# A change to a kernel

A Trainium2 kernel in raw Bass. Each change is traced through the code before it is run; then its result is given, and at the end why.

## The inputs

From the reference program:

~~~python
D_MODEL = 1024
BATCH = 1
SEQ = 256
DEPTH = 1
CHUNK = 64
CONV_CH = D_MODEL
CONV_K = 31
D_INNER = 2 * D_MODEL
HEAD_DIM = 64
N_HEADS = D_INNER // HEAD_DIM
N_GROUPS = 8
HEADS_PER_GROUP = N_HEADS // N_GROUPS
D_STATE = 128
SSM_CONV_K = 4
XBC_CH = D_INNER + 2 * N_GROUPS * D_STATE
FFN_HIDDEN = ((8 * D_MODEL // 3 + 255) // 256) * 256
RMS_EPS = 1e-6
LN_EPS = 1e-5
OFF_Z = 2 * CONV_CH
OFF_XBC = OFF_Z + D_INNER
OFF_DT = OFF_XBC + XBC_CH
OFF_GATE = OFF_DT + N_HEADS
IN_COLS = OFF_GATE + 2 * D_MODEL
LRU_HEADS = 16
LRU_HEAD_DIM = 64
D_LRU = LRU_HEADS * LRU_HEAD_DIM
SC_GROUPS = 8
SC_GROUP_DIM = 64
D_SC = SC_GROUPS * SC_GROUP_DIM
D_MIX = D_LRU + D_SC
D_IN = 2 * D_LRU + 3 * D_SC
LRU_CONV_WIDTH = 4
SC_CONV_WIDTH = 3
RG_C = 8.0
D_FF = 3 * D_MODEL
FFN_CONV_WIDTH = 3
EPS = 1e-6
_drawn_inputs = setup_inputs
def setup_inputs(seed=0):
    out = dict(first_inputs(seed))
    for name, value in second_inputs(seed + 1).items():
        if name != "x":
            out[name + "_2"] = value
    return out
def setup_inputs(seed=0):
    import zlib
    import numpy as np
    out = dict(_drawn_inputs(seed))
    spreads = {}
    factors = {'gate_b': 8.0,
     'glu_b': 4.783,
     'conv_ln_b': 5.726,
     'conv_pw_b': 3.452,
     'ssm_conv_b': 2.689,
     'norm1_g_2': 5.926,
     'lru_conv_b_2': 27.568,
     'lru_ba_2': 64.0,
     'lru_bx_2': 64.0,
     'norm2_g_2': 46.376,
     'final_g_2': 7.493}
    for name, (base, spread) in spreads.items():
        noise = np.random.default_rng([zlib.crc32(name.encode()), seed]).standard_normal(out[name].shape)
        drawn = base * np.exp(spread * noise) if base else spread * noise
        out[name] = jnp.asarray(drawn.astype(out[name].dtype))
    for name, factor in factors.items():
        out[name] = (out[name] * factor).astype(out[name].dtype)
    return out
~~~

## The kernel

This version passes the check below. Parts that the changes do not touch are left out, as marked.

~~~python
from contextlib import ExitStack
import numpy as np
import concourse.bass as bass
from concourse import mybir
F32 = mybir.dt.float32
F32R = mybir.dt.float32r
ALU = mybir.AluOpType
ACT = mybir.ActivationFunctionType
P = 128
T = 256
D = 1024
KD = D // P
TT = T // P
PIECE = 8 * P
RING = 8
LEAD = 6
# ... lines 17 to 20 left out
PAD = CONV_K - 1
# ... lines 22 to 28 left out
KF = FFN // P
D_LRU = 1024
D_SC = 512
KSC = D_SC // P
# ... lines 33 to 35 left out
KF2 = FFN2 // P
FFN_K = 3
RMS_EPS = 1e-6
# ... lines 39 to 57 left out
OUT2 = LRUG0 + KD
UP2 = OUT2 + KD + KSC
# ... lines 60 to 101 left out
def split_order(p, turn=0):
    return sum(q not in NATIVE for q in range(p)) + 1 + (6 if p < GATES0 else 8) * turn
STAGED_FFN1 = KD
class Count:
    def __init__(self, sem):
        self.sem, self.n, self.turn = sem, 0, None
    def value(self):
        return self.n if self.turn is None else self.n + self.per * self.turn
    def up(self, instruction):
        instruction.then_inc(self.sem, 1)
# ... lines 112 to 118 left out
def hybrid_kernel(nc, x_in, weights, params_in, w_dt, lru_w, consts, out):
    cs_dram = nc.dram_tensor("cs_dram", [HEADS + HPG, T], F32).ap()
    stack = ExitStack()
    with stack:
        def sb(name, shape, dt=F32, scope=stack):
            return scope.enter_context(nc.sbuf_tensor(name, shape, dt))
        def sem(name):
            return stack.enter_context(nc.semaphore(name))
# ... lines 127 to 130 left out
        h_hi = sb("h_hi", [P, KD, T], F32R)
        h_lo = sb("h_lo", [P, KD, T], F32R)
# ... lines 133 to 139 left out
        scale = sb("scale", [P, TT])
# ... lines 141 to 155 left out
        sq_wide = sb("sq_wide", [P, KD, PAD + T])
        m_wide = sb("m_wide", [P, KD, T])
# ... lines 158 to 178 left out
        hid_hi = sb("hid_hi", [P, KF2, T], F32R, s4)
        hid_lo = sb("hid_lo", [P, KF2, T], F32R, s4)
# ... lines 181 to 192 left out
        xp, rg = sq_wide, m_wide
        def staging(k):
            return (stage if k % 4 < 2 else stage2)[:, k % 2, :]
        rs, rs2 = mean[:, :], sq_sum[:, 1, :]
        A = [stack.enter_context(nc.psum_tensor(f"A{i}", [P, 512], F32)) for i in range(4)]
        B = stack.enter_context(nc.psum_tensor("B", [P, 4, 512], F32))
        sums = A[3][:, 0:TT]
        rstd = A[3][:, T:2 * T]
        def acc_out(m):
            return B[:, m % 4, (m // 4) * T:(m // 4 + 1) * T]
        def down1_done(m):
            return DOWN1 + 2 * KD + (DOWN1_REST * m + DOWN1_REST - 1) // 8 + 1
        def ends_piece(m):
            return (DOWN1_REST * m + DOWN1_REST) % 8 == 0
        def outputs_ended(m):
            return sum(not ends_piece(q) for q in range(m + 1))
        def out2_done(m):
            return OUT2 + KSC + m + 1
        def down2_done(m):
            return DOWN2 + 2 * KD + m + 1
# ... lines 213 to 219 stand in the diff
        LRU_BANKS = [A[n][:, 0:T] for n in range(3)] + [B[:, n, 0:T] for n in range(4)] + [A[3][:, 0:T]]
        SC_BANKS = [A[0][:, 0:T]] + [B[:, n, 0:T] for n in range(4)] + [A[3][:, 0:T]]
        GATE_BANKS = [A[n][:, 0:T] for n in (1, 2, 0, 3)]
        def block_bank(c):
            return A[1 + c % 2]
        def sc_bank(n):
            return SC_BANKS[n % 6]
        loaded = [sem(f"loaded{i}") for i in range(RING)]
        x_loaded = [sem("x_loaded0"), sem("x_loaded1")]
        const_loaded, wdt_loaded = sem("const_loaded"), sem("wdt_loaded")
        gain_loaded, gained, first_scaled = sem("gain_loaded"), sem("gained"), sem("first_scaled")
        par_loaded, first_scale = sem("par_loaded"), sem("first_scale")
        first_half = sem("first_half")
        hi_ready, lo_ready, pieces_done = sem("hi_ready"), sem("lo_ready"), sem("pieces_done")
        constants_written = sem("constants_written")
        squares_ready, sums_ready, squares_summed = sem("squares_ready"), sem("sums_ready"), sem("squares_summed")
        mean_ready, scale_ready, rstd_ready = sem("mean_ready"), sem("scale_ready"), sem("rstd_ready")
        staged, stage_hi, operand_ready = sem("staged"), sem("stage_hi"), sem("operand_ready")
        act_steps, dve_steps, pool_steps = sem("act_steps"), sem("dve_steps"), sem("pool_steps")
        dt_raw_ready, dt_raw_used, cs_ready, tok_psum, scale_read = (
            sem("dt_raw_ready"), sem("dt_raw_used"), sem("cs_ready"), sem("tok_psum"), sem("scale_read"))
        gates_ready, rs_ready, rs2_ready, scaled = sem("gates_ready"), sem("rs_ready"), sem("rs2_ready"), sem("scaled")
        dt_parts_ready, dt_scaled, stack_ready, dt_exp = (
            sem("dt_parts_ready"), sem("dt_scaled"), sem("stack_ready"), sem("dt_exp"))
        cs_stored, csrow_loaded = sem("cs_stored"), sem("csrow_loaded")
        gate_ready, pairs_drained, drained = sem("gate_ready"), sem("pairs_drained"), sem("drained")
        conv_ready, silu_ready = sem("conv_ready"), sem("silu_ready")
        cb_ready, cb_used, xt_ready, xdt_ready = sem("cb_ready"), sem("cb_used"), sem("xt_ready"), sem("xdt_ready")
        dec_ready, m_ready, y_ready, yz_ready = sem("dec_ready"), sem("m_ready"), sem("y_ready"), sem("yz_ready")
        ysq_ready, first_tap = sem("ysq_ready"), sem("first_tap")
        conv_operand_ready, mixed_ready = sem("conv_operand_ready"), sem("mixed_ready")
        m_copied = sem("m_copied")
        conv_high, conv_low = sem("conv_high"), sem("conv_low")
        conv_sum_ready, centred, conv_norm, mix_drained = (
            sem("conv_sum_ready"), sem("centred"), sem("conv_norm"), sem("mix_drained"))
        x_new, lru_w_loaded, c_ready, sp_exp = sem("x_new"), sem("lru_w_loaded"), sem("c_ready"), sem("sp_exp")
        copied, xp_ready, bd_ready, bd_drained, a_ready, m2_ready, mult_ready, gelu_ready = (
            sem("copied"), sem("xp_ready"), sem("bd_ready"), sem("bd_drained"), sem("a_ready"), sem("m2_ready"),
            sem("mult_ready"), sem("gelu_ready"))
        sc_copied, tap_ready, conv2_ready = sem("sc_copied"), sem("tap_ready"), sem("conv2_ready")
        lru_tap, sc_ready, lru_ready = sem("lru_tap"), sem("sc_ready"), sem("lru_ready")
# ... lines 261 to 266 stand in the diff
            return par[:, AT[name] + c:AT[name] + c + n]
        def dcol(name, c):
            return par[:, bass.ds(c + AT[name], 1)]
        block = stack.enter_context(nc.Block())
        @block.sync
        def _(sp_):
            for half_x in range(2):
                ks = slice(half_x * KD // 2, (half_x + 1) * KD // 2)
                sp_.dma_start(x[:, ks, :], x_in[:, ks, :]).then_inc(x_loaded[half_x], 16)
            for half_w in range(2):
                at = slice(half_w * PIECE // 2, (half_w + 1) * PIECE // 2)
                sp_.dma_start(raw[:, 0, at], weights[0, :, 0, at]).then_inc(first_half if half_w == 0 else loaded[0], 16)
            for p, src in enumerate(stream_order()):
                if p == 0:
                    assert src == 0
                    continue
                s = p % RING
                if p >= RING:
                    if p - RING in NATIVE:
                        sp_.wait_ge(pieces_done, p - RING + 1)
                    else:
                        sp_.wait_ge(lo_ready, split_order(p - RING))
                sp_.dma_start(raw[:, s, :], weights[src // 2, :, src % 2, :]).then_inc(loaded[s], 16)
# ... lines 290 to 293 left out
            for c in range(0, DVE_OUT, 2):
                sp_.wait_ge(out_ready, c // 2 + 1)
                sp_.dma_start(out[:, c:c + 2, :], m_wide[:, c:c + 2, :]).then_inc(stored, 16)
            sp_.wait_ge(stored, 16 * (DVE_OUT // 2 + KD - DVE_OUT))
        @block.gpsimd
        def _(pool):
# ... lines 300 to 305 left out
            def rsqrt(n):
                pool.wait_ge(mean_ready, n)
                nc.gpsimd.tensor_tensor(scale[:, :], moment[:, :], half[:, :], ALU.pow).then_inc(scale_ready, 1)
# ... lines 309 to 318 left out
            for c in range(DVE_OUT, KD):
                pool.wait_ge(weighted, c + 1)
                nc.gpsimd.tensor_tensor(m_wide[:, c, :], m_wide[:, c, :], rs, ALU.mult).then_inc(pool_out, 1)
        @block.tensor
        def _(pe):
            mm = nc.tensor.matmul
            def tile(slot, j, hi, lo, dst, first, last, free=False):
                wh = w_hi[:, slot, j * P:(j + 1) * P]
                wl = w_lo[:, slot, j * P:(j + 1) * P]
                mm(dst, wh, lo, start=first, stop=False, skip_group_check=free)
                mm(dst, wh, hi, start=False, stop=False, skip_group_check=free)
                return mm(dst, wl, hi, start=False, stop=last, skip_group_check=free)
            def native_loaded(p, turn=0):
                pe.wait_ge(loaded[p % RING], 16 * (p // RING + 1) + 16 * turn)
            def native_piece(p, dst, operand, ready=None):
                native_loaded(p)
                for k in range(KD):
                    if ready is not None:
                        pe.wait_ge(ready, k + 1)
                    ins = mm(dst, raw[:, p % RING, k * P:(k + 1) * P], operand[:, k, :], start=k == 0, stop=k == KD - 1)
                ins.then_inc(pieces_done, 1)
            def chunk_piece(p, turn, dst, hi, lo, operand=None):
                pe.wait_ge(lo_ready, split_order(p, turn))
                for k in range(KD):
                    if operand is not None:
                        pe.wait_ge(operand_ready, operand + k + 1)
                    ins = tile(p % RING, k, hi[:, k, :], lo[:, k, :], dst, k == 0, k == KD - 1)
                ins.then_inc(pieces_done, 1)
            def clear_accumulators():
                for b in range(4):
                    mm(B[:, b, 0:TT], zero[:, :].bitcast(F32), zero[:, 0:TT].bitcast(F32), start=True, stop=False,
                       skip_group_check=True)
            def two_pieces(p, bank0, bank1, hi, lo, ready, n):
                pe.wait_ge(lo_ready, split_order(p + 1))
                for k in range(KD):
                    pe.wait_ge(ready, n + k + 1)
                    for j, bank in enumerate((bank0, bank1)):
# ... lines 356 to 362 stand in the diff
                for t in range(TT):
                    mm(norm_bank[:, t:t + 1], sq_sum[:, 0, t * P:(t + 1) * P], ones[:, 0:1], start=False, stop=False,
                       skip_group_check=True)
                for c in (KD - 2, KD - 1):
                    pe.wait_ge(squares_ready, squares_n + c + 1)
                    for t in range(TT):
# ... lines 369 to 374 stand in the diff
            def scaled_four(p, operand, summed_n, norm_n, banks, norm_bank):
                pe.wait_ge(lo_ready, split_order(p + 3))
                for k in range(KD):
                    pe.wait_ge(operand_ready, operand + k + 1)
                    for j in range(4):
                        ins = tile((p + j) % RING, k, h_hi[:, k, :], h_lo[:, k, :], banks[j], k == 0, k == KD - 1)
                        if k == KD - 1:
                            ins.then_inc(pieces_done, 1)
                summed_squares(summed_n, norm_bank)
                chunk_piece(p + 4, 0, banks[4], h_hi, h_lo)
                spread_scale(norm_n, norm_bank)
                chunk_piece(p + 5, 0, banks[5], h_hi, h_lo)
            def summed_squares(n, bank=A[3]):
                pe.wait_ge(squares_summed, n)
                for t in range(TT):
                    ins = mm(bank[:, t:t + 1], sq_sum[:, 0, t * P:(t + 1) * P], ones[:, 0:1], start=True, stop=True)
                ins.then_inc(sums_ready, 1)
            def spread_scale(n, bank=A[3]):
                pe.wait_ge(scale_ready, n)
                for t in range(TT):
                    ins = mm(bank[:, T + t * P:T + (t + 1) * P], scale[:, t:t + 1].to_broadcast([P, P]), ident, start=True,
                             stop=True)
                ins.then_inc(rstd_ready, 1)
# ... lines 398 to 410 left out
            ins.then_inc(pieces_done, 1)
# ... lines 412 to 420 left out
            ins.then_inc(pieces_done, 1)
# ... lines 422 to 426 left out
            for c in range(1, KD):
                for j in range(2):
                    if c >= 2:
                        pe.wait_ge(pairs_drained, c - 1)
# ... lines 431 to 435 left out
                    if p == GLU0 + 5:
                        pe.wait_ge(stack_ready, 1)
                        pe.wait_ge(dt_scaled, 1)
                        mm(B[0:HEADS, 1, 0:T], stack_of[:, :], dt_parts, start=True, stop=True).then_inc(dt_raw_ready, 1)
            def step_transposes():
                pe.wait_ge(cs_ready, 1)
                pe.wait_ge(pairs_drained, KD)
# ... lines 443 to 449 left out
            def single(p, o, turn=0, g=0):
                if o >= 3:
                    pe.wait_ge(drained, o - 2 + 6 * g)
                else:
                    pe.wait_ge(pairs_drained, KD - 1 if o < 2 else KD)
# ... lines 455 to 462 left out
            def cb(g):
# ... lines 464 to 466 left out
                mm(A[3][:, T:T + P], gb[:, 0, P:T], gb[:, 1, P:T], start=True, stop=True).then_inc(cb_ready, 1)
# ... lines 468 to 550 left out
            pe.wait_ge(rs_ready, 1)
# ... lines 552 to 561 left out
            def down_turns(p, turns, operand):
                with pe.Fori(0, turns) as i:
                    for m in range(KD):
                        pe.wait_ge(lo_ready, split_order(p + m, i))
                        if m == 0:
                            pe.wait_ge(operand_ready, i * 8 + (operand + 8))
# ... lines 568 to 571 left out
                        ins.then_inc(pieces_done, 1)
# ... lines 573 to 576 left out
            for n in range(DOWN1_REST * KD):
                p = DOWN1 + 2 * KD + n // 8
                m, k = n // DOWN1_REST, n % DOWN1_REST
                if n % 8 == 0:
                    pe.wait_ge(lo_ready, split_order(p))
                if m == 0:
                    pe.wait_ge(operand_ready, done1 + 2 * KD + k + 1)
# ... lines 584 to 587 left out
                if n % 8 == 7:
                    ins.then_inc(pieces_done, 1)
# ... lines 590 to 592 left out
            ops = done1 + KF
# ... lines 594 to 603 left out
            pe.wait_ge(rs_ready, 2)
# ... lines 605 to 628 left out
            ops += KD
            for n in range(KSC * KD):
                p = OUT2 + n // 8
# ... lines 632 to 636 left out
                ins = mm(acc_out(m), raw[:, p % RING, n % 8 * P:(n % 8 + 1) * P], sc[:, k, :], start=False, stop=False,
                         skip_group_check=True)
                if n % 8 == 7:
                    ins.then_inc(pieces_done, 1)
            for m in range(KD):
                p = OUT2 + KSC + m
                pe.wait_ge(lo_ready, split_order(p))
                if m >= 4:
                    pe.wait_ge(x_new, 2 * KD + m - 3)
                for k in range(KD):
                    if m == 0:
                        pe.wait_ge(operand_ready, ops + k + 1)
# ... lines 649 to 666 stand in the diff
                p = DOWN2 + 2 * KD + m
                pe.wait_ge(lo_ready, split_order(p))
                if m == 0:
                    pe.wait_ge(operand_ready, ops + KD + KF2)
                if m >= 4:
                    pe.wait_ge(x_new, 3 * KD + m - 3)
                for k in range(8):
                    ins = tile(p % RING, k, hid_hi[:, 2 * KD + k, :], hid_lo[:, 2 * KD + k, :], acc_out(m), False, False,
                               True)
                ins.then_inc(pieces_done, 1)
            spread_residual(8, 16, 7 * KD, A[2][:, :], 0)
            for t in range(TT):
                ins = mm(pool_rstd[:, t * P:(t + 1) * P], scale[:, t:t + 1].to_broadcast([P, P]), ident, start=True, stop=True)
            ins.then_inc(rstd_ready, 1)
        @block.scalar
        def _(act):
            F = nc.scalar.activation
            own = Count(act_steps)
            def split_hi(p, turn=0):
                if p >= PIECES or p in NATIVE:
                    return
                s = p % RING
                act.wait_ge(loaded[s], 16 * (p // RING + 1) + 16 * turn)
                if p >= RING:
                    act.wait_ge(pieces_done, p + 1 - RING + 8 * turn)
                F(w_hi[:, s, :], raw[:, s, :], ACT.Copy).then_inc(hi_ready, 1)
            def split_stage(n, dst, turn=0, per=0):
                act.wait_ge(staged, n + 1 + per * turn)
                F(dst, stage[:, n % 2, :], ACT.Copy).then_inc(stage_hi, 1)
            act.dma_start(par[:, 0:EARLY_PAR], params_in[:, 0:EARLY_PAR]).then_inc(gain_loaded, 16)
            for c in range(KD):
                act.wait_ge(x_loaded[c // (KD // 2)], 16)
                F(acc[:, c, :], x[:, c, :], ACT.Square).then_inc(squares_ready, 1)
            for k in range(KD):
                act.wait_ge(staged, k + 1)
                F(h_hi[:, k, :], hf[:, k, :], ACT.Copy).then_inc(stage_hi, 1)
            act.wait_ge(rstd_ready, 1)
            F(rs, up1_rstd, ACT.Copy).then_inc(first_scale, 1)
# ... lines 705 to 708 left out
            for c in range(KD):
# ... lines 710 to 712 left out
                else:
                    split_hi(p + LEAD - 1)
                    act.wait_ge(pieces_done, p + 1)
                if c >= 2:
                    act.wait_ge(pairs_drained, c - 1)
                F(stage2[:, c % 2, :], A[2 * (c % 2)][:, 0:T] if c else stage2[:, 0, :], ACT.Sigmoid,
                  bias=col("glu_b", KD + c)).then_inc(gate_ready, 1)
# ... lines 720 to 722 left out
                if c == 2:
# ... lines 724 to 729 left out
                    F(dtw[0:HEADS, 5, :], dtw[0:HEADS, 4, :], ACT.Exp, scale=-1.0).then_inc(dt_exp, 1)
# ... lines 731 to 736 left out
            def load_csrow(g):
                at = slice(g * HPG, (g + 1) * HPG) if isinstance(g, int) else bass.ds(g * HPG, HPG)
                src = cs_dram[at, :]
                act.dma_start(csrow[:, :, :], src.partition_broadcast(P)).then_inc(csrow_loaded, 16)
            def drain_input(s, o, p, turn):
                act.wait_ge(pieces_done, p + 1 + 8 * turn)
                if s < 4:
                    F(ubuf[:, s, SSM_K - 1:], ring(o), ACT.Copy).then_inc(drained, 1)
# ... lines 745 to 748 left out
            def first_taps(g):
                act.wait_ge(drained, drained_by(g, 3))
                dyn = not isinstance(g, int)
                for j in range(4):
# ... lines 753 to 755 left out
                    F(gb[:, j, :], ubuf[:, j, SSM_K - 1:], ACT.Identity, scale=w, bias=b).then_inc(first_tap, 1)
# ... lines 757 to 846 left out
            for n in range(2 * KD - EARLY):
# ... lines 848 to 858 left out
                if n == 10:
                    for c in range(KD):
                        act.wait_ge(centred, c + 1)
                        F(v[:, c, 0:T], acc[:, c, :], ACT.Square).then_inc(squares_ready, 1)
# ... lines 863 to 866 left out
            def mixed_high(m):
                act.wait_ge(mixed_ready, m + 1)
                F(h_hi[:, m, :], mixed[:, m, :], ACT.Copy).then_inc(stage_hi, 1)
# ... lines 870 to 875 left out
            def copy_and_square(src, dst_copy, dst_square):
                F(dst_square, src, ACT.Square).then_inc(squares_ready, 1)
                F(dst_copy, src, ACT.Copy).then_inc(m_copied, 1)
            for m in range(KD):
                split_hi(MIX0 + m + LEAD)
                act.wait_ge(pieces_done, MIX0 + m + 1)
                copy_and_square(A[(72 + m) % 3][:, 0:T], m_wide[:, m, :], sq_wide[:, m, 0:T])
            def residual_squares(n, first=0, end=0):
                for c in range(KD):
                    for p in splits_before(c, out2_done, first, end - 1):
                        split_hi(p + LEAD)
                    act.wait_ge(x_new, n + c + 1)
                    F(sq_wide[:, c, 0:T], x[:, c, :], ACT.Square).then_inc(squares_ready, 1)
                for p in range(max(end - 1, 0), end):
                    split_hi(p + LEAD)
            def scaled_operand(n, gain, norm_n, scale_of_token, ahead):
                for c in range(KD):
                    act.wait_ge(x_new, n + c + 1)
                    F(h_hi[:, c, :], x[:, c, :], ACT.Identity, scale=col(gain, c)).then_inc(stage_hi, 1)
                    F(sq_wide[:, c, 0:T], x[:, c, :], ACT.Square).then_inc(squares_ready, 1)
                for p in ahead:
                    split_hi(p)
                act.wait_ge(rstd_ready, norm_n)
                F(rs, scale_of_token, ACT.Copy).then_inc(rs_ready, 1)
            scaled_operand(0, "ffn_pre_g", 12, up1_rstd, range(UP1 + LEAD, UP1 + UP_LEAD))
            def ffn_pair(p, turn, n, dst):
# ... lines 902 to 905 left out
                F(dst, stage[:, (p // 2) % 2, :], ACT.Copy).then_inc(stage_hi, 1)
# ... lines 907 to 919 left out
            F(sp[:, 1, :], sp[:, 0, :], ACT.Exp, scale=-1.0).then_inc(sp_exp, 1)
            for m in range(KD):
                for p in splits_before(m, down1_done, DOWN1 + UP_LEAD - LEAD, LRUX0):
                    split_hi(p + LEAD)
                if ends_piece(m):
                    act.wait_ge(pieces_done, down1_done(m))
# ... lines 926 to 930 left out
            def lru_first_tap(c):
                act.wait_ge(copied, c + 1)
                F(xp[:, c, 0:T], u2[:, c % 2, LRU_K - 1:], ACT.Identity, scale=col("lru_conv_w_2", c * LRU_K + LRU_K - 1),
                  bias=col("lru_conv_b_2", c)).then_inc(lru_tap, 1)
            def lru_gates(c):
                act.wait_ge(bd_ready, c + 1)
                F(rg[:, c, :], block_bank(c)[:, 0:T], ACT.Sigmoid, bias=col("lru_ba_2", c)).then_inc(act_steps, 1)
                own.n += 1
                F(ig[:, c, :], block_bank(c)[:, T:2 * T], ACT.Sigmoid, bias=col("lru_bx_2", c)).then_inc(bd_drained, 1)
# ... lines 940 to 944 left out
            for n in range(3 * KSC):
                if SC0 + n + LRU_LEAD < OUT2:
                    split_hi(SC0 + n + LRU_LEAD)
                if n in (2, 3):
                    lru_gates(KD - 4 + n)
                if 4 <= n < 8:
                    act.wait_ge(c_ready, 1)
                    act.wait_ge(bd_drained, KD)
                    for c in range(2 * n - 8, 2 * n - 6):
                        own.up(F(a_t[:, c, :], rg[:, c, :], ACT.Exp, scale=sp[:, 7, c:c + 1]))
                        own.up(F(th[:, c, :], rg[:, c, :], ACT.Tanh, scale=sp[:, 7, c:c + 1]))
                if n == 7:
                    act.wait_ge(act_steps, own.n)
                    F(rg[:, :, :], a_t[:, :, :], ACT.Square).then_inc(a_ready, 1)
            act.wait_ge(m2_ready, 1)
            F(th[:, :, :], th[:, :, :], ACT.Sqrt, scale=-1.0).then_inc(mult_ready, 1)
            for c in range(KD):
                act.wait_ge(scaled, KF + c + 1)
                F(stage2[:, c % 2, :], stage2[:, c % 2, :], ACT.Gelu_apprx_tanh).then_inc(gelu_ready, 1)
            for p in range(OUT2 + KSC, OUT2 + LEAD):
                split_hi(p)
            act.wait_ge(pieces_done, OUT2)
# ... lines 967 to 977 stand in the diff
                F(hid_hi[:, at, :].rearrange("p a t -> p (a t)"), stage[:, b, :], ACT.Copy).then_inc(stage_hi, 1)
# ... lines 979 to 1003 stand in the diff
            gelu2(KF2 - 1, 1)
            hid2_high(KF2 - 1, 1)
            staged_n += KF2
            for p in range(DOWN2, PIECES):
                split_hi(p + LEAD)
            for c in range(KD):
                act.wait_ge(x_new, 3 * KD + c + 1)
                F(sq_wide[:, c, 0:T], x[:, c, :], ACT.Square).then_inc(squares_ready, 1)
                F(m_wide[:, c, :], x[:, c, :], ACT.Identity, scale=col("final_g_2", c)).then_inc(weighted, 1)
            act.wait_ge(rstd_ready, 17)
            F(rs, pool_rstd, ACT.Copy).then_inc(last_scale, 1)
            for c in range(DVE_OUT, KD):
                act.wait_ge(pool_out, c - DVE_OUT + 1)
                act.dma_start(out[:, c, :], m_wide[:, c, :]).then_inc(stored, 16)
        @block.vector
        def _(dve):
# ... lines 1020 to 1023 left out
            def split_lo(p, turn=0):
                if p >= PIECES or p in NATIVE:
                    return
                s = p % RING
                dve.wait_ge(hi_ready, split_order(p, turn))
                V.tensor_tensor(w_lo[:, s, :], raw[:, s, :], w_hi[:, s, :].bitcast(F32), ALU.subtract).then_inc(lo_ready, 1)
            def operand_low(n, src, hi, lo):
                dve.wait_ge(stage_hi, n + 1)
                V.tensor_tensor(lo, src, hi.bitcast(F32), ALU.subtract).then_inc(operand_ready, 1)
            def moment_of(n, count, eps, src=sums):
                dve.wait_ge(sums_ready, n)
                return V.tensor_scalar(moment[:, :], src, 1.0 / count, eps, ALU.mult, ALU.add)
# ... lines 1036 to 1064 left out
            def add_square(src, n0, c):
# ... lines 1066 to 1068 left out
                dve.wait_ge(squares_ready, n0 + c + 1)
# ... lines 1070 to 1082 left out
            for c in range(KD):
                dve.wait_ge(x_loaded[c // (KD // 2)], 16)
                V.tensor_scalar(v[:, c, PAD:], x[:, c, :], col("mix_pre_g", c), None, ALU.mult).then_inc(gained, 1)
            sum_squares(acc, 0)
            moment_of(1, D, RMS_EPS, up1_sums).then_inc(mean_ready, 1)
# ... lines 1088 to 1095 left out
            V.tensor_tensor(stage2[:, 0, :], A[0][:, 0:T], rs, ALU.mult).then_inc(first_scaled, 1)
            first_value = own.up(V.tensor_tensor(v[:, 0, PAD:], A[1][:, 0:T], rs, ALU.mult))
            V.tensor_tensor(dt_parts, B[:, 0, 0:T], rs, ALU.mult).then_inc(dt_scaled, 1)
# ... lines 1099 to 1101 left out
            def glu_product(c):
                p = GLU0 + 2 * c
                dve.wait_ge(pieces_done, p + 2)
# ... lines 1105 to 1160 left out
            def conv_inputs(g, js):
# ... lines 1162 to 1166 left out
                for k in range(SSM_K - 1):
                    for j in js:
                        src = ubuf[:, j, k:k + T]
# ... lines 1170 to 1281 left out
            V.tensor_copy(tok[:, :, :], A[3][:, 0:5 * HEADS].rearrange("p (a b) -> p a b", a=5)).then_inc(scale_read, 1)
# ... lines 1283 to 1316 left out
            for c in range(KD):
                V.tensor_tensor(acc[:, c, :], acc[:, c, :], mean[:, :], ALU.subtract).then_inc(centred, 1)
            sum_squares(v, KD)
            split_lo(PW0 + 3)
            moment_of(11, D, LN_EPS).then_inc(mean_ready, 1)
            split_lo(PW0 + 4)
            dve.wait_ge(rstd_ready, 10)
            for c in range(KD + 2):
# ... lines 1325 to 1327 left out
                if c >= 2:
                    dve.wait_ge(conv_high, c - 1)
                    V.tensor_tensor(conv_lo[:, c - 2, :], acc[:, c - 2, :], conv_hi[:, c - 2, :].bitcast(F32),
                                    ALU.subtract).then_inc(conv_low, 1)
            split_lo(PW0 + 5)
            dve.wait_ge(pieces_done, PW0)
# ... lines 1334 to 1336 left out
            hi_n = KD
            for m in range(KD + 2):
                if m < KD:
                    dve.wait_ge(pieces_done, PW0 + m + 1)
# ... lines 1341 to 1350 left out
                if m < KD:
                    split_lo(PW0 + m + LEAD)
                if m >= 2:
                    operand_low(hi_n + m - 2, mixed[:, m - 2, :], h_hi[:, m - 2, :], h_lo[:, m - 2, :])
            hi_n += KD
            def residual_scaled(sums_n, norm_n, gain, next_gain, hi_n, copied_n, sums, rstd):
                moment_of(sums_n, D, RMS_EPS, sums).then_inc(mean_ready, 1)
                dve.wait_ge(rstd_ready, norm_n)
                last = []
                for c in range(KD + 2):
                    if c < KD:
                        dve.wait_ge(m_copied, copied_n + c + 1)
                        last.append(own.up(V.scalar_tensor_tensor(m_wide[:, c, :], m_wide[:, c, :], col(gain, c),
                                                                  rstd, ALU.mult, ALU.mult)))
                    for k in (0,) if c == 0 else range(max(c - 1, 1), min(c, KD)):
                        after(last[k])
                        V.tensor_tensor(x[:, k, :], x[:, k, :], m_wide[:, k, :], ALU.add).then_inc(x_new, 1)
                    if c >= 2:
                        dve.wait_ge(stage_hi, hi_n + c - 1)
# ... lines 1370 to 1377 stand in the diff
                        operand_low(hi_n + k - 2, staging(k - 2), h_hi[:, k - 2, :], h_lo[:, k - 2, :])
                    if k < KD:
                        if k >= 4:
# ... lines 1381 to 1387 stand in the diff
                    add_square(sq_wide, 2 * KD, c)
                if c == KD - 3:
                    add_squares_up()
            residual_scaled(12, 11, "mix_post_g", "ffn_pre_g", hi_n, 0, up1_sums, up1_rstd)
            sum_squares(sq_wide, 3 * KD)
            for p in range(UP1 + LEAD, UP1 + UP_LEAD):
                split_lo(p)
            moment_of(13, D, RMS_EPS, up1_sums).then_inc(mean_ready, 1)
            hi_n += KD
            def lru_rates():
                dve.wait_ge(sp_exp, 1)
                log1p_first(sp[:, 1, :], sp[:, 2, :], sp[:, 3, :], sp[:, 4, :], sp[:, 5, :])
                log1p_powers(sp[:, 3, :], sp[:, 5, :], (13, 11, 9, 7, 5, 3))
                log1p_last(sp[:, 2, :], sp[:, 3, :], sp[:, 6, :])
                n = own.up(V.tensor_scalar(sp[:, 2, :], col("lru_lambda_2", 0, KD), -1.0, 0.0, ALU.mult, ALU.max))
# ... lines 1403 to 1406 left out
            def ffn_pair(p, turn, pair, hi, lo):
                b = (p // 2) % 2
                banks = UP1_BANKS[(p - UP1) % 8:(p - UP1) % 8 + 2]
                dve.wait_ge(pieces_done, p + 1 + 8 * turn)
                dve.wait_ge(staged, pair + (STAGED_FFN1 - 1))
                V.tensor_tensor(stage2[:, b, :], banks[0], rs, ALU.mult).then_inc(scaled, 1)
                split_lo(p + UP_LEAD, turn)
                dve.wait_ge(pieces_done, p + 2 + 8 * turn)
                dve.wait_ge(operand_ready, pair + (hi_n - 1))
# ... lines 1416 to 1420 left out
                dve.wait_ge(stage_hi, pair + (hi_n + 1))
                V.tensor_tensor(lo, stage[:, b, :], hi.bitcast(F32), ALU.subtract).then_inc(operand_ready, 1)
            dve.wait_ge(rs_ready, 1)
# ... lines 1424 to 1449 left out
            moment_of(15, D, RMS_EPS).then_inc(mean_ready, 1)
# ... lines 1451 to 1454 left out
            dve.wait_ge(rs_ready, 2)
            def lru_input(c):
                dve.wait_ge(pieces_done, LRUX0 + c + 1)
                if c >= 2:
                    dve.wait_ge(xp_ready, c - 1)
                V.tensor_tensor(u2[:, c % 2, LRU_K - 1:], LRU_BANKS[c], rs, ALU.mult).then_inc(copied, 1)
# ... lines 1461 to 1484 left out
            for n_ in range(3 * KSC):
                k, j = n_ // 3, n_ % 3
                if j == 0:
                    dve.wait_ge(pieces_done, SC0 + n_ + 1)
# ... lines 1489 to 1493 left out
                if j == 1:
                    dve.wait_ge(sc_copied, k + 1)
                    dve.wait_ge(pieces_done, SC0 + n_ + 1)
# ... lines 1497 to 1512 left out
                if j == 2:
                    dve.wait_ge(pieces_done, SC0 + n_ + 1)
# ... lines 1515 to 1527 left out
            for c in range(KD):
                dve.wait_ge(pieces_done, LRUG0 + c + 1)
                if c >= 2:
                    dve.wait_ge(lru_ready, c - 1)
                V.tensor_tensor(stage2[:, c % 2, :], GATE_BANKS[c % 4], rs, ALU.mult).then_inc(scaled, 1)
                if c == 1:
                    dve.wait_ge(mult_ready, 1)
                    after(own.value())
                    after(own.up(V.tensor_tensor(ig[:, :, :], ig[:, :, :], th[:, :, :], ALU.mult)))
                    own.up(V.tensor_tensor_scan(xp[:, 0, 0:T], a_t[:, 0, :], ig[:, 0, :], 0.0, ALU.mult, ALU.add))
                if c:
                    n = own.up(V.tensor_tensor_scan(xp[:, c, 0:T], a_t[:, c, :], ig[:, c, :], 0.0, ALU.mult, ALU.add))
                    after(n - 1)
                    lru_output(c - 1)
            after(n)
            lru_output(KD - 1)
            dve.wait_ge(lru_ready, KD)
            for p in range(OUT2 + KSC, OUT2 + LEAD):
                split_lo(p)
# ... lines 1547 to 1565 stand in the diff
                dve.wait_ge(gelu_ready, n + (KD + 1))
                dve.wait_ge(pairs_drained, n + (KD + 1))
                V.tensor_tensor(stage[:, b, :], tap[0][:, b, :], tap[1][:, b, :], ALU.mult).then_inc(staged, 1)
            def hid2_low(n, b):
                dve.wait_ge(stage_hi, n + (hi_n + 1))
                at = slice(n, n + 1) if isinstance(n, int) else bass.ds(n, 1)
# ... lines 1572 to 1578 stand in the diff
                last = {}
                for k, half_ in ((1, 0), (1, 1), (0, 0), (0, 1)):
                    if k == 1:
                        dve.wait_ge(tap_ready, n * 2 + (half_ + 1))
                    else:
                        after(last[half_])
# ... lines 1585 to 1591 stand in the diff
                    elif half_ == 0:
                        ins.then_inc(conv2_ready, 1)
                    else:
                        ins.then_inc(pairs_drained, 1)
# ... lines 1596 to 1607 stand in the diff
                    ffn2_pair(j, i)
                own.leave(UP2_TURNS - 1)
            hid2_product(KF2 - 1, 1)
            hid2_low(KF2 - 1, 1)
            for p in range(DOWN2, PIECES):
                split_lo(p + LEAD)
            add_accumulated(down2_done, 7 * KD)
            moment_of(17, D, RMS_EPS).then_inc(mean_ready, 1)
            dve.wait_ge(rstd_ready, 16)
            for c in range(0, DVE_OUT, 2):
                dve.wait_ge(weighted, c + 2)
                V.tensor_tensor(m_wide[:, c:c + 2, :], m_wide[:, c:c + 2, :], rstd.unsqueeze(1).to_broadcast([P, 2, T]),
# ... lines 1620 to 1627 left out
def pack_weights(a):
    w_in, w2 = a["w_in"][0], a["w_in_2"][0]
# ... lines 1630 to 1722 left out
~~~

## The check

Each version is built for the chip and then run in the instruction-level simulator with its race detector on. The run must end, and the outputs must be finite and agree with the reference within bounds. A version can fail by a data race, a semaphore race, a deadlock, NaN or inf, wrong values, a read of memory that it has not written, or a refusal by the build. The simulator fills memory that was never written with NaN and refuses most reads of bytes that still belong to an earlier tile. The race detector takes semaphore waits and drains, with what follows from them, as order. Queue order serves between TensorE's matmuls and transposes, except in the row-tile case below; on another engine it does not order a compute instruction's write after an earlier compute instruction's read, whatever the distance. It also counts as data races, when nothing orders them, two engines on one PSUM bank and 32-partition quadrant, reads included; two matmuls from different row tiles of one tiling mode into one bank and quadrant; and two Pool instructions in which different Q7 cores both read or both write the same 16 partitions, the cores being counted from each operand's start partition. A wait on an engine's compute instruction covers its earlier compute instructions. Most reads of SBUF or PSUM bytes last written under another tensor's name are refused, padding included.

## Change 1, to the kernel above

~~~diff
--- before.py
+++ after.py
@@ -213,7 +213,9 @@
         def splits_before(m, done, first, end):
             return range(done(m - 1) + 1 if m else first, min(done(m) + 1, end))
         UP1_BANKS = [A[n][:, 0:T] for n in range(4)] + [B[:, n, 0:T] for n in (1, 2, 0, 3)]
-        UP2_BANKS = UP1_BANKS[4:] + UP1_BANKS[:4]
+        UP2_BANKS = [B[:, n, 0:T] for n in range(3)] + [A[0][:, 0:T], B[:, 3, 0:T]] + [A[n][:, 0:T] for n in (1, 2, 3)]
+        weighted_hi, weighted_lo = hid_hi[:, 2 * KD:3 * KD, :], hid_lo[:, 2 * KD:3 * KD, :]
+        early_up = m_wide[:, 0:4, :]
         up1_sums, up1_rstd = B[:, 3, 0:TT], B[:, 3, T:2 * T]
         DVE_OUT = 6
         pool_rstd = A[2][:, T:2 * T]
@@ -261,6 +263,7 @@
         sc_x_used = sem("sc_x_used")
         out_ready, stored = sem("out_ready"), sem("stored")
         output_done = sem("output_done")
+        early_scaled = sem("early_scaled")
         weighted, pool_out = sem("weighted"), sem("pool_out")
         last_scale = sem("last_scale")
         def col(name, c, n=1):
@@ -356,7 +359,7 @@
                         ins = tile((p + j) % RING, k, hi[:, k, :], lo[:, k, :], bank, k == 0, k == KD - 1)
                         if k == KD - 1:
                             ins.then_inc(pieces_done, 1)
-            def spread_residual(summed_n, norm_n, squares_n, bank, after=8, norm_bank=A[3]):
+            def residual_sums(summed_n, squares_n, norm_bank):
                 pe.wait_ge(squares_summed, summed_n)
                 mm(norm_bank[:, 0:TT], zero[:, :].bitcast(F32), zero[:, 0:TT].bitcast(F32), start=True, stop=False,
                    skip_group_check=True)
@@ -369,6 +372,8 @@
                         ins = mm(norm_bank[:, t:t + 1], sq_wide[:, c, t * P:(t + 1) * P], ones[:, 0:1], start=False,
                                  stop=c == KD - 1, skip_group_check=True)
                 ins.then_inc(sums_ready, 1)
+            def spread_residual(summed_n, norm_n, squares_n, bank, after=8, norm_bank=A[3]):
+                residual_sums(summed_n, squares_n, norm_bank)
                 stay_clocked(bank, 4)
                 spread_scale(norm_n, norm_bank)
                 stay_clocked(bank, after)
@@ -649,18 +654,32 @@
                     ins = tile(p % RING, k, h_hi[:, k, :], h_lo[:, k, :], acc_out(m), False, False, True)
                 ins.then_inc(pieces_done, 1)
             ops += KD
-            spread_residual(7, 15, 6 * KD, A[2][:, :], 5)
+            pe.wait_ge(lo_ready, split_order(UP2 + 3))
+            pe.wait_ge(x_new, 2 * KD + 7)
+            for k in range(KD):
+                pe.wait_ge(operand_ready, ops + k + 1)
+                for j in range(4):
+                    ins = tile((UP2 + j) % RING, k, weighted_hi[:, k, :], weighted_lo[:, k, :], UP2_BANKS[j], k == 0,
+                               k == KD - 1)
+                    if k == KD - 1:
+                        ins.then_inc(pieces_done, 1)
+                if k == 0:
+                    residual_sums(7, 6 * KD, A[3])
+                if k == 2:
+                    spread_scale(15)
+            ops += KD
             def up2_pair(j, turn):
                 for half_ in range(2):
                     chunk_piece(UP2 + 2 * j + half_, turn, UP2_BANKS[2 * j + half_], h_hi, h_lo)
-            two_pieces(UP2, UP2_BANKS[0], UP2_BANKS[1], h_hi, h_lo, operand_ready, ops)
-            for j in range(1, 4):
-                up2_pair(j, 0)
+            chunk_piece(UP2 + 4, 0, UP2_BANKS[4], h_hi, h_lo, ops)
+            chunk_piece(UP2 + 5, 0, UP2_BANKS[5], h_hi, h_lo)
+            pe.wait_ge(rs_ready, 3)
+            up2_pair(3, 0)
             with pe.Fori(1, UP2_TURNS) as i:
                 for j in range(4):
                     pe.wait_ge(pairs_drained, i * 4 + (KD + j - 3))
                     up2_pair(j, i)
-            pe.wait_ge(pairs_drained, KD + KF2 - 2)
+            pe.wait_ge(pairs_drained, KD + KF2 - 1)
             clear_accumulators()
             down_turns(DOWN2, 2, ops + KD)
             for m in range(KD):
@@ -967,11 +986,19 @@
             for c in range(KD):
                 act.wait_ge(lru_ready, c + 1)
                 F(h_hi[:, c, :], lru[:, c, :], ACT.Copy).then_inc(stage_hi, 1)
-            residual_squares(2 * KD, OUT2, UP2)
+            for c in range(KD):
+                for p in splits_before(c, out2_done, OUT2, UP2 - 1):
+                    split_hi(p + LEAD)
+                act.wait_ge(x_new, 2 * KD + c + 1)
+                F(sq_wide[:, c, 0:T], x[:, c, :], ACT.Square).then_inc(squares_ready, 1)
+                F(weighted_hi[:, c, :], x[:, c, :], ACT.Identity, scale=col("norm2_g_2", c)).then_inc(stage_hi, 1)
+            for p in range(UP2 - 1, UP2 + 2):
+                split_hi(p + LEAD)
             for k in range(KD):
                 act.wait_ge(staged, staged_n + k + 1)
                 F(h_hi[:, k, :], staging(k), ACT.Copy).then_inc(stage_hi, 1)
             staged_n += KD
+            F(rs, rstd, ACT.Copy).then_inc(rs_ready, 1)
             def hid2_high(n, b):
                 act.wait_ge(staged, n + (staged_n + 1))
                 at = slice(n, n + 1) if isinstance(n, int) else bass.ds(n, 1)
@@ -979,25 +1006,30 @@
             def gelu2(n, b):
                 act.wait_ge(conv2_ready, n + 1)
                 F(tap[0][:, b, :], tap[0][:, b, :], ACT.Gelu_apprx_tanh).then_inc(gelu_ready, 1)
-            def ffn2_pair(j, i, first=False):
+            def ffn2_pair(j, i, first=False, early=False):
                 p = UP2 + 2 * j
                 b = j % 2
                 n = i * 4 + j
                 for half_ in range(2):
-                    act.wait_ge(pieces_done, p + half_ + 1 + 8 * i)
+                    if early:
+                        act.wait_ge(early_scaled, 2 * j + half_ + 1)
+                    else:
+                        act.wait_ge(pieces_done, p + half_ + 1 + 8 * i)
                     if half_ == 0:
                         act.wait_ge(staged, n + (staged_n - 1))
                     at = n * (2 * FFN_K) + (half_ * FFN_K + 2)
                     w2 = col("ffn_conv_w_2", at) if isinstance(n, int) else dcol("ffn_conv_w_2", at)
-                    F(tap[half_][:, b, :], UP2_BANKS[2 * j + half_], ACT.Identity, scale=w2).then_inc(tap_ready, 1)
+                    src = early_up[:, 2 * j + half_, :] if early else UP2_BANKS[2 * j + half_]
+                    F(tap[half_][:, b, :], src, ACT.Identity, scale=w2).then_inc(tap_ready, 1)
                     if half_ == 0 and not first:
                         gelu2(n - 1, 1 - b)
                     if half_ == 1 and not first:
                         hid2_high(n - 1, 1 - b)
-                    split_hi(p + half_ + LEAD, i)
+                    if not first:
+                        split_hi(p + half_ + LEAD, i)
             tap = (stage2, stage3)
             for j in range(4):
-                ffn2_pair(j, 0, j == 0)
+                ffn2_pair(j, 0, j == 0, j < 2)
             with act.Fori(1, UP2_TURNS) as i:
                 for j in range(4):
                     ffn2_pair(j, i)
@@ -1370,8 +1402,7 @@
                         V.scalar_tensor_tensor(h_lo[:, c - 2, :], x[:, c - 2, :], col(next_gain, c - 2),
                                                h_hi[:, c - 2, :].bitcast(F32), ALU.mult,
                                                ALU.subtract).then_inc(operand_ready, 1)
-            def normed_operand(sums_n, norm_n, gain, hi_n):
-                moment_of(sums_n, D, RMS_EPS).then_inc(mean_ready, 1)
+            def normed_operand(norm_n, gain, hi_n):
                 dve.wait_ge(rstd_ready, norm_n)
                 for k in range(KD + 2):
                     if k >= 2:
@@ -1381,7 +1412,6 @@
                             dve.wait_ge(operand_ready, hi_n + k - 3)
                         V.scalar_tensor_tensor(staging(k), x[:, k, :], col(gain, k), rstd, ALU.mult,
                                                ALU.mult).then_inc(staged, 1)
-                split_lo(UP2 - 1 + LEAD)
             for c in range(KD):
                 split_lo(MIX0 + c + LEAD)
                 if c < KD - 2:
@@ -1547,19 +1577,36 @@
             for c in range(KD):
                 operand_low(hi_n + c, lru[:, c, :], h_hi[:, c, :], h_lo[:, c, :])
             hi_n += KD
+            def weighted_low(c, n):
+                dve.wait_ge(stage_hi, n + c + 1)
+                V.scalar_tensor_tensor(weighted_lo[:, c, :], x[:, c, :], col("norm2_g_2", c),
+                                       weighted_hi[:, c, :].bitcast(F32), ALU.mult, ALU.subtract).then_inc(operand_ready, 1)
             def add_accumulated(done, n0, first=0, end=0):
                 for m in range(KD):
-                    for p in splits_before(m, done, first, end - 1):
-                        split_lo(p + LEAD)
                     dve.wait_ge(pieces_done, done(m))
                     V.tensor_tensor(x[:, m, :], x[:, m, :], acc_out(m), ALU.add).then_inc(x_new, 1)
                     if 1 <= m < KD - 1:
                         add_square(sq_wide, n0, m - 1)
                     if m == KD - 2:
                         add_squares_up()
+                    if end and m:
+                        weighted_low(m - 1, hi_n)
+                    if m < KD - 1:
+                        for p in splits_before(m, done, first, end - 1):
+                            split_lo(p + LEAD)
+                if end:
+                    weighted_low(KD - 1, hi_n)
             add_accumulated(out2_done, 6 * KD, OUT2, UP2)
-            normed_operand(16, 15, "norm2_g_2", hi_n)
             hi_n += KD
+            moment_of(16, D, RMS_EPS).then_inc(mean_ready, 1)
+            for p in range(out2_done(KD - 2) + 1, UP2 + 2):
+                split_lo(p + LEAD)
+            normed_operand(15, "norm2_g_2", hi_n)
+            hi_n += KD
+            dve.wait_ge(rs_ready, 3)
+            for q in range(4):
+                dve.wait_ge(pieces_done, UP2 + q + 1)
+                V.tensor_tensor(early_up[:, q, :], UP2_BANKS[q], rs, ALU.mult).then_inc(early_scaled, 1)
             staged_n += KD
             tap = (stage2, stage3)
             def hid2_product(n, b):
@@ -1572,7 +1619,7 @@
                 V.tensor_tensor(hid_lo[:, at, :].rearrange("p a t -> p (a t)"), stage[:, b, :],
                                 hid_hi[:, at, :].rearrange("p a t -> p (a t)").bitcast(F32),
                                 ALU.subtract).then_inc(operand_ready, 1)
-            def ffn2_pair(j, i, first=False):
+            def ffn2_pair(j, i, first=False, early=False):
                 p = UP2 + 2 * j
                 b = j % 2
                 n = i * 4 + j
@@ -1585,7 +1632,8 @@
                     sh = FFN_K - 1 - k
                     at = n * (2 * FFN_K) + (half_ * FFN_K + k)
                     w = col("ffn_conv_w_2", at) if isinstance(n, int) else dcol("ffn_conv_w_2", at)
-                    ins = V.scalar_tensor_tensor(tap[half_][:, b, sh:], UP2_BANKS[2 * j + half_][:, 0:T - sh], w,
+                    src = early_up[:, 2 * j + half_, 0:T - sh] if early else UP2_BANKS[2 * j + half_][:, 0:T - sh]
+                    ins = V.scalar_tensor_tensor(tap[half_][:, b, sh:], src, w,
                                                  tap[half_][:, b, sh:], ALU.mult, ALU.add)
                     if k == 1:
                         last[half_] = own.up(ins)
@@ -1596,12 +1644,12 @@
                     if k == 1 and half_ == 0:
                         if not first:
                             hid2_product(n - 1, 1 - b)
-                        split_lo(p + LEAD, i)
+                            split_lo(p + LEAD, i)
                 if not first:
                     hid2_low(n - 1, 1 - b)
-                split_lo(p + 1 + LEAD, i)
+                    split_lo(p + 1 + LEAD, i)
             for j in range(4):
-                ffn2_pair(j, 0, j == 0)
+                ffn2_pair(j, 0, j == 0, j < 2)
             with dve.Fori(1, UP2_TURNS) as i:
                 own.enter(i - 1, 8)
                 for j in range(4):
~~~

### Trace

1. The diff, hunk by hunk.
- Layout: `UP2_BANKS` becomes B0, B1, B2, A0, B3, A1, A2, A3. `weighted_hi/lo` are views of `hid_hi/lo` rows 16 to 23, and `early_up` is `m_wide[:, 0:4]`.
- New semaphore `early_scaled`.
- PE: `residual_sums` is split out of `spread_residual`. The first four UP2 pieces use the weighted operand, and pieces UP2+4 and UP2+5 use `h_hi/h_lo`. There is a wait on `rs_ready` 3, and the wait before the clear rises by one.
- ACT: the residual loop also writes `weighted_hi` and splits pieces UP2+5 to UP2+7. It copies `rstd` into `rs`, and early pairs read `early_up`.
- DVE: `normed_operand` loses its moment and its `split_lo(UP2 - 1 + LEAD)`. `add_accumulated` gains `weighted_low` and moves its splits. A new split loop and four scaled copies are added, and the first pair no longer splits.

2. PSUM at the start of UP2. Is an accumulator half still unread when `start=True` lands in its bank? `acc_out(m)` is B[m % 4], low half for m below 4. PE waits `x_new` at `2 * KD + 7`, so m=0 to 6 are read, which covers both halves of B0, B1 and B2. B3's high half (m=7) is still open, but B3 is first written by piece UP2+4. That piece follows k=7 of the first four, whose `operand_ready` comes from `weighted_low(7)`, after the m=7 add on DVE. Closed.

3. A3. PE writes sums at k=0 and the spread at k=2, where it waits `scale_ready` 15. DVE gives that moment after `weighted_low(7)`, and it needs only `sums_ready` 16 from PE, incremented at k=0. There is no cycle. ACT reads `rstd` only after the eighth `staged`, so DVE has finished with it. PE next writes A3 in `up2_pair(3, 0)`, after `pe.wait_ge(rs_ready, 3)`. Closed.

4. Operand counts. The weighted operand takes `operand_ready` ops+1 to ops+8. Then `ops += KD`, `chunk_piece(UP2 + 4, ..., ops)` takes the next eight, and `down_turns(DOWN2, 2, ops + KD)` follows. DVE raises `hi_n` by KD after each of the two groups, which agrees. `hid_hi` rows 16 to 23 are rewritten only late in the UP2 turns, after PE has read them as weighted rows. What the `s4` space shares with earlier scopes is on lines left out.

5. Bank reuse in the turns. At i=1, j=0 PE waits `pairs_drained` KD+1, so pair 0 is finished. The clear touches B0 to B3. The last user of B3 is pair n=22 (j=2), and KD+KF2-1 counts it when KF2=24. Closed.

6. The splits on ACT. KSC = 512/128 = 4, so UP2 = OUT2+12 and `out2_done(m)` = OUT2+5+m. LEAD = 6. Before the loop, pieces OUT2+4 and OUT2+5 are split.
- m=0: p = OUT2 to OUT2+5, giving OUT2+6 to OUT2+11.
- m=1: p = OUT2+6, giving UP2.
- m=2 to 5: UP2+1, UP2+2, UP2+3, UP2+4.
- m=6: `range(OUT2+11, min(OUT2+12, OUT2+11))`, empty. m=7 is empty too.
- Then `for p in range(UP2 - 1, UP2 + 2)` gives UP2+5, UP2+6 and UP2+7.
All are present. Pair 0 then skips its two, and pair 1 gives UP2+8 and UP2+9.

7. The same on DVE. `add_accumulated(out2_done, 6 * KD, OUT2, UP2)` passes `end - 1` = UP2-1, so m=0 to 5 give OUT2+6 to UP2+4 and m=6 is empty. The following loop is `range(out2_done(KD - 2) + 1, UP2 + 2)`. With KD-2=6, `out2_done(6)` is OUT2+4+6+1 = OUT2+11, and one more is OUT2+12 = UP2. The loop runs p = UP2 and UP2+1, splitting UP2+6 and UP2+7. Who splits UP2+5? The old line `split_lo(UP2 - 1 + LEAD)` did, and it is removed. The four `early_up` copies split nothing, pair 0 is guarded by `if not first`, and pair 1 starts at UP2+8. Piece UP2+5 never gets its low part. It is not in `NATIVE` on the evidence of its use: `chunk_piece(UP2 + 5, ...)` reads `w_lo`, as `up2_pair` does for that slot in later turns.

8. First effect. Let N = `split_order(UP2 + 5)`. After UP2+4, `lo_ready` is N-1. The split of UP2+6 waits `hi_ready` N+1, which ACT reaches, and raises `lo_ready` to N. PE's wait for UP2+5 passes on that increment and reads `w_lo` slot (UP2+5) % 8, still holding the low part of piece UP2-3. These are finite, written bytes. Is it a race? The old write is covered by its own earlier `lo_ready`. The next write, for UP2+13, follows `hi_ready`, and ACT gave that only after `pieces_done` UP2+6. The `w_hi` read is ordered through DVE's wait on `hi_ready`. No race follows, only a stale low part.

9. Onward. Every later count is one behind: piece q's wait is met by the split of q+1. Does the ring stall early? The DMA of piece p waits `split_order(p - 8)`, met by the split of p-7. The hi split of q+1 needs `pieces_done` q-6, already given when PE stands at q. The UP2 loops add 8 per turn to both sides, so the deficit stays at one. Slots keep moving up to the end.

10. The end. On DVE, `for p in range(DOWN2, PIECES): split_lo(p + LEAD)` returns for indices of PIECES and above, so no extra increment comes. The total of `lo_ready` is `split_order(last) - 1`. PE's last piece, `DOWN2 + 2 * KD + 7`, does `pe.wait_ge(lo_ready, split_order(p))` and needs the full count. DVE meanwhile waits `pieces_done` in `add_accumulated(down2_done, 7 * KD)` for m=7. ACT waits the last `x_new`, and the output stores wait behind them. Nothing else increments `lo_ready`, since only `split_lo` does.

11. Weighing. The missing low split of UP2+5 is certain on every schedule. It makes one hidden block slightly wrong, but outputs are compared only if the run ends. The same omission leaves the last weight piece waiting for an increment that does not exist. The banks and operand counts closed. The unseen scope sharing behind `weighted_hi` is a residual risk of a race. The forecast is a hang at the end of the second down projection.

Verdict before the run: it deadlocks (chance of passing: 3 in 100).

### Result

The version deadlocked.

~~~text
DeadlockException: Deadlock detected!
simulate(): machine quiescent with 11 timeline(s) still parked — deadlock:
  The program has branches, so an instruction said to be still to come may never run.
  Core 0: PE is stuck at I-5659 (EventSemaphore, just before kernel.py:331): lo_ready (Sem119) is 264 and must be >= 265. Everything found on this core that adds to it has run; DVE I-9921 (TensorTensor, kernel.py:1061) is the last in program order.
  Core 0: PL is stuck at I-682 (TensorTensor, kernel.py:311): mean_ready (Sem125) is 15 and must be >= 16. DVE I-9951 (TensorScalarPtr, kernel.py:1067) would add 1, but comes 1 instruction after I-9949, where DVE is stuck.
  Core 0: ACT is stuck at I-7284 (Activation, kernel.py:1043): x_new (Sem173) is 31 and must be >= 32. DVE I-9949 (TensorTensor, kernel.py:1587) would add 1, but DVE is stuck at it.
  Core 0: SP is stuck at I-631 (DMACopy, kernel.py:299): out_ready (Sem192) is 0 and must be >= 1. DVE I-9954 (TensorTensor, kernel.py:1667) would add 1, but comes 3 instructi
~~~

## Trying a fix

Step 7 of the trace found it: the DVE loop begins at UP2, so no line splits UP2+5. Step 10 predicted PE's last `lo_ready` wait, here 264 against 265. The ACT loop beside it begins at UP2-1, and the DVE loop has to match.

~~~diff
--- before.py
+++ after.py
@@ -1600,5 +1600,5 @@
             hi_n += KD
             moment_of(16, D, RMS_EPS).then_inc(mean_ready, 1)
-            for p in range(out2_done(KD - 2) + 1, UP2 + 2):
+            for p in range(UP2 - 1, UP2 + 2):
                 split_lo(p + LEAD)
             normed_operand(15, "norm2_g_2", hi_n)
~~~

DVE now splits UP2+5, UP2+6 and UP2+7 in ACT's order, so `lo_ready` gains the missing increment and each later count names its own piece. The high split of UP2+5 needs only finished OUT2 pieces, and PE can complete k=0 without it, so no cycle arises. The moment stays ahead of the splits. The remaining risk is a race or stale name behind the left-out `s4` scope of `weighted_hi`, or values not yet compared. Chance of passing: 87 in 100.

The patched version passed the check.

The run confirms that the missing low split was the fault: the program now ends and its outputs pass, though the patched version was not run on a chip. The patch cures the fault by supplying one piece of work that was absent, and takes back no part of the change. The ACT range already begins at UP2-1, so no other printed place needs mending. The guess about the `s4` space brought no failure.

## Why change 1 failed

The rule comes from the code: each PE wait on `lo_ready` for `split_order(p)` counts increments that only `split_lo` gives, one per split piece. A piece left out makes every later count one short, and the last piece has no successor to make it good. The starting kernel covered the seam with `split_lo(UP2 - 1 + LEAD)` after the normed operand.

A chip would hang too, since the increment does not exist in the program. Before that, the skipped piece would multiply by a stale low part (from the code; no run shows its values).

The trace in hindsight. The forecast was right. Steps 7 and 10 decided it, and both hold. Step 7 took UP2+5 as outside `NATIVE`, whose definition is left out, from its use of `w_lo`; step 5 took KF2 as 24, which rests on `KF2 = FFN2 // P` with the line that sets `FFN2` left out; the printed `D_FF = 3 * D_MODEL` gives the same 24. Step 4 left open what shares the space of `hid_hi`; the patched version keeps those same lines, so the check finds no fault there. The stale low part of step 8 comes from the same omission, and the patched version does not have it.

To carry over. When a change moves or re-bounds the loops that run ahead on a ring, list the piece numbers each engine splits across the seam and compare the two lists. One skipped increment of a counted semaphore can stay hidden behind its successors until the last wait.
